# A change to a kernel

A Trainium2 kernel in raw Bass for eight cores. Each change is traced through the code before it is run; then its result is given, and at the end why.

## The inputs

From the reference program:

~~~python
D_MODEL = 1024
BATCH = 1
SEQ = 1024
DEPTH = 1
CHUNK = 64
PLE_DIM = 256
EPS = 1e-6
ATT_HEADS = 16
ATT_KV_HEADS = 4
ATT_HEAD_DIM = 64
WINDOW = 128
WINDOW_CHUNKS = WINDOW // CHUNK
REL_BUCKETS = 32
REL_MAX_DIST = 128
SSM_D_INNER = 2 * D_MODEL
SSM_HEAD_DIM = 64
SSM_HEADS = SSM_D_INNER // SSM_HEAD_DIM
SSM_GROUPS = 4
SSM_STATE = 128
SSM_CONV = 4
SSM_CONV_DIM = SSM_D_INNER + 2 * SSM_GROUPS * SSM_STATE
PEER_HEADS = 8
PEER_N_KEYS = 128
PEER_EXPERTS = PEER_N_KEYS * PEER_N_KEYS
PEER_TOPK = 16
PEER_QUERY_DIM = 256
PEER_HALF = PEER_QUERY_DIM // 2
PEER_TOKEN_BLOCK = 128
ATT_Q_W = ATT_HEADS * ATT_HEAD_DIM
ATT_KV_W = ATT_KV_HEADS * ATT_HEAD_DIM
IN_SPLITS = (ATT_Q_W, ATT_KV_W, ATT_KV_W, SSM_D_INNER, SSM_CONV_DIM, SSM_HEADS, D_MODEL, D_MODEL)
IN_WIDTH = sum(IN_SPLITS)
kernel_name = "hybrid_swa_ssd_peer_block"
~~~

The reference program's inputs, by name, type and shape, before any split over the cores:

~~~text
x: float32 [1, 1024, 1024]
p: float32 [1, 1, 1024, 256]
norm_mix_g: float32 [1, 1024]
w_in: float32 [1, 1024, 8736]
q_norm_g: float32 [1, 64]
k_norm_g: float32 [1, 64]
attn_sinks: float32 [1, 16]
rel_bias: float32 [32, 16]
conv_w: float32 [1, 4, 3072]
conv_b: float32 [1, 3072]
dt_bias: float32 [1, 32]
a_log: float32 [1, 32]
d_skip: float32 [1, 32]
ssm_norm_g: float32 [1, 2048]
w_o_attn: float32 [1, 1024, 1024]
w_o_ssm: float32 [1, 2048, 1024]
w_out: float32 [1, 1024, 1024]
norm_ffn_g: float32 [1, 1024]
w_peer_q: float32 [1, 1024, 2048]
peer_sub_keys: float32 [1, 8, 2, 128, 128]
peer_u: float32 [1, 16384, 1024]
peer_v: float32 [1, 16384, 1024]
norm_ple_g: float32 [1, 1024]
w_ple_gate: float32 [1, 1024, 1024]
w_ple: float32 [1, 256, 1024]
~~~

## The kernel

This version passes the check below. Parts that the changes do not touch are left out, as marked.

~~~python
import concourse.bass as bass
import concourse.mybir as mybir
from concourse.bass_utils import run_bass_kernel_spmd
from contextlib import ExitStack
import numpy as np
F32 = mybir.dt.float32
F32R = mybir.dt.float32r
U32 = mybir.dt.uint32
ACT = mybir.ActivationFunctionType
# ... lines 10 to 15 stand in the diff
D = 1024
KD = D // P
BLOCKS = T // P
OWN = BLOCKS - 1
EPS = 1e-6
GROUPS = 4
SSM_HEADS = 32
INNER = 2048
TAPS = 4
HEADS_PER_GROUP = SSM_HEADS // GROUPS
# ... lines 26 to 39 left out
class Links:
    def __init__(self, engine, semaphore):
        self.engine, self.semaphore, self.count = engine, semaphore, 0
    def __call__(self, *instructions):
        for instruction in instructions:
            self.count += 1
            instruction.then_inc(self.semaphore, 1)
        self.engine.wait_ge(self.semaphore, self.count)
# ... lines 48 to 52 left out
def flat(ap):
    return ap.rearrange("p a b -> p (a b)")
class Constants:
    def __init__(self, nc, ctx):
        self.identity, self.later, self.upto, self.ones = (
            ctx.enter_context(nc.sbuf_tensor("const_" + what, [P, P], F32))[:] for what in ("identity", "later", "upto", "ones"))
class Stream:
    PLACES = 4
    def __init__(self, nc, ctx):
        with nc.sbuf_tensor("split_input", [P, 2, KD, T], F32R) as split_input:
# ... lines 63 to 70 left out
    def load(self, engine, weights, c):
        engine.dma_start(flat(self.place(c)), weights[c * P:(c + 1) * P, :]).then_inc(self.arrived[c % self.PLACES], 16)
# ... lines 73 to 76 left out
    def tile(self, c, t, k):
        at = t * D + k * P
        return self.place(c)[:, at // HALF, at % HALF:at % HALF + P]
Q_HEADS, KV_HEADS, HEAD_DIM = 16, 4, 64
HEADS_PER_KV = Q_HEADS // KV_HEADS
HEAD_ORDER = (0, 2, 1, 3)
# ... lines 83 to 94 stand in the diff
TURN_B = {2: (0, 1), 5: (2,), X_AT: (5,)}
SPLIT_BEHIND = {0: 2, 1: 5, 4: X_AT} | {n - 2: n for n in range(X_AT + 1, CONV_TILES)}
def prefix_phase(nc, a, const, stream, banks, halo_h, rstd_col, y_own, bias, rel_row_dram):
    name = "prefix"
    ctx = Phase(nc)
    with ctx:
        def sb(what, shape, dt=F32):
            return ctx.enter_context(nc.sbuf_tensor(f"{name}_{what}", shape, dt))
        def ps(what, shape):
            return ctx.enter_context(nc.psum_tensor(f"{name}_{what}", shape, F32))
        def sem(what):
            return ctx.semaphore(f"{name}_{what}")
        two = range(2)
        DEPTH = 4
        h_hi, h_lo = stream.split_input[:, 0, :, :], stream.split_input[:, 1, :, :]
        staging = sb("staging", [P, DEPTH, T])
        decay = staging[:, 0:2, :].rearrange("p b (h t) -> p b h t", h=HEADS_PER_GROUP)
        x_scaled = staging[:, 2:4, :].rearrange("p b (c k) -> p b c k", c=BLOCKS)
        RAW = 3
        w_raw, w_hi, w_lo = sb("w_raw", [P, RAW, D]), sb("w_hi", [P, 2, D], F32R), sb("w_lo", [P, 2, D], F32R)
        wdt_raw, wdt_parts = sb("wdt_raw", [P, KD, SSM_HEADS]), sb("wdt_parts", [P, KD, 2 * SSM_HEADS], F32R)
        wdt_hi, wdt_lo = wdt_parts[:, :, 0:SSM_HEADS], wdt_parts[:, :, SSM_HEADS:]
        square = sb("square", [P, 2, T])
        steps_in = square[:, 0, :].rearrange("p (h t) -> p h t", h=HEADS_PER_GROUP)
        diagonal = square[:, 0, :].rearrange("p (c t) -> p c t", t=P)
        dt_rows = square[0:2 * SSM_HEADS, 1, :]
        gain = sb("gain", [P, KD])
        taps = sb("taps", [P, CONV_TILES, TAPS + 1])
        mean, aux = sb("mean", [P, BLOCKS]), sb("aux", [P, BLOCKS])
        rstd = sb("rstd", [P, T])
        padded = sb("padded", [P, T + TAPS - 1])
        square_sum = padded[:, 0:T]
# ... lines 127 to 137 stand in the diff
        valid = sb("valid", [P, BLOCKS])
        dt_bias, rate, d_skip = (sb(what, [P, SSM_HEADS]) for what in ("dt_bias", "rate", "d_skip"))
        dt = sb("dt", [P, BLOCKS, SSM_HEADS])
        work = [sb(f"work{k}", [P, BLOCKS, SSM_HEADS]) for k in range(4)]
        step = sb("step", [P, BLOCKS, SSM_HEADS])
        after = sb("after", [P, OWN, SSM_HEADS])
        weight = sb("weight", [P, BLOCKS, SSM_HEADS])
        grown = sb("grown", [P, SSM_HEADS])
        odd_banks = ps("odd_banks", [P, 2, HALF])
        turn = ps("turn", [P, 2, HALF])
        small = ps("small", [P, HALF])
        sums = ps("sums", [P, 4, P])
        turn_blocks = turn[:, :, :].rearrange("p a (c k) -> p (a c) k", k=P)
        raw_in = [sem(f"raw_in{b}") for b in range(RAW)]
        a_in = [sem(f"a_in{b}") for b in range(DEPTH)]
        (gain_in, small_in, wdt_in, taps_in, high, low, product, evacuated, convolved, silued, turned, b_kept, skipped,
         a_high, a_low, squared, added, summed, inverted, rooted, root_made, root_spread, rstd_ready, chain,
# ... lines 155 to 161 stand in the diff
                "root_made", "root_spread", "rstd_ready", "chain", "wdt_high", "wdt_split", "dt_made", "dt_rows_ready",
# ... lines 163 to 169 stand in the diff
            return TILES[n][0] == "c"
        def order(n):
            return SPLIT.index(n)
        def bank(n):
            return flat((odd_banks if n % 2 else banks)[:, :, :])
        block = ctx.enter_context(nc.Block())
        @block.sync
# ... lines 177 to 194 stand in the diff
                else:
                    sp.wait_ge(low, order(n - RAW) + 1)
                load(n)
            sp.wait_ge(rest_used, 1)
            for c in range(stream.PLACES):
                if c == stream.PLACES // 2:
                    sp.wait_ge(product, CONV_TILES)
# ... lines 202 to 231 stand in the diff
            pool.wait_ge(dt_acted, 1)
            link(pool.tensor_scalar(one_more, small_exp, 1.0, None, ALU.add))
            pool.sem_inc(dt_asked, 1)
            link(pool.tensor_scalar(rounded, one_more, -1.0, None, ALU.add))
            link(pool.tensor_scalar(lost, rounded, 0.0, None, ALU.is_equal))
            link(pool.tensor_tensor(rounded, rounded, lost, ALU.add))
            pool.sem_inc(rounded_ready, 1)
# ... lines 239 to 241 left out
            pool.wait_ge(rounded_inverted, 1)
            link(pool.tensor_tensor(small_exp, small_exp, rounded, ALU.mult))
            link(pool.tensor_tensor(lost, lost, small_exp, ALU.add))
            link(pool.tensor_scalar(raw_dt, raw_dt, 0.0, None, ALU.max))
            link(pool.tensor_tensor(dt[:], raw_dt, lost, ALU.add))
            link(pool.tensor_tensor(dt[:], dt[:], valid[:].unsqueeze(2).to_broadcast(STEPS), ALU.mult))
            link(pool.tensor_tensor(step[:], dt[:], rate[:].unsqueeze(1).to_broadcast(STEPS), ALU.mult))
            link(pool.tensor_scalar(step[:], step[:], -1.0, None, ALU.mult))
            link(pool.memset(after[:, OWN - 1, :], 0.0))
            for c in range(OWN - 2, -1, -1):
                link(pool.tensor_tensor(after[:, c, :], after[:, c + 1, :], step[:, c + 1, :], ALU.add))
            pool.sem_inc(steps_ready, 1)
        @block.tensor
        def _(pe):
            def multiply_block(n, k, w, h, start, stop):
                for half in two:
                    mm = pe.matmul(bank(n)[:, half * HALF:(half + 1) * HALF], w[:, order(n) % 2, k * P:(k + 1) * P],
                                   h[:, k, half * HALF:(half + 1) * HALF], start=start, stop=stop)
                return mm
            def multiply_input(n, k):
                multiply_block(n, k, w_hi, h_lo, k == 0, False)
                multiply_block(n, k, w_hi, h_hi, False, False)
                mm = multiply_block(n, k, w_lo, h_hi, False, k == KD - 1)
                if k == KD - 1:
                    mm.then_inc(product, 1)
            def multiply_last():
                n = CONV_TILES - 1
                pe.wait_ge(evacuated, n - 1)
                pe.wait_ge(low, order(n) + 1)
                for k in range(KD):
                    mm = multiply_block(n, k, w_hi, h_lo, k == 0, False)
                mm.then_inc(rest_used, 1)
                for k in range(KD):
                    multiply_block(n, k, w_hi, h_hi, False, False)
                    mm = multiply_block(n, k, w_lo, h_hi, False, k == KD - 1)
                mm.then_inc(product, 1)
            def keys_and_values(b, blocks=range(KD)):
                pe.wait_ge(evacuated, CONV_TILES - 1)
                stream.wait(pe, 0)
                for k in blocks:
                    pe.matmul(banks[:, b, :], halo_h[:, k, b * P:(b + 1) * P], stream.columns(0, k), start=(k == 0),
# ... lines 283 to 301 stand in the diff
                    mm = pe.matmul(turn[:, 0, c:c + 1], square_sum[:, c * P:(c + 1) * P], const.ones[:, 0:1],
                                   start=True, stop=True)
                mm.then_inc(summed, 1)
            def spread_root():
                pe.wait_ge(root_made, 1)
                for half in two:
                    mm = pe.matmul(turn[:, half, :], const.ones,
                                   diagonal[:, 4 * half:4 * half + 4, :].rearrange("p a b -> p (a b)"),
                                   start=True, stop=True)
                mm.then_inc(root_spread, 1)
            def multiply_dt():
                pe.wait_ge(wdt_split, 1)
                for k in range(KD):
                    if k == KD // 4:
                        spread_root()
                    parts = ((2 * SSM_HEADS, h_hi), (SSM_HEADS, h_lo))
                    for n_pass, (rows, h) in enumerate(parts if k < KD - 1 else parts[::-1]):
                        for half, out in enumerate((small[0:rows, :], flat(sums[0:rows, :, :]))):
                            mm = pe.matmul(out, wdt_parts[:, k, 0:rows], h[:, k, half * HALF:(half + 1) * HALF],
                                           start=(k == 0 and n_pass == 0), stop=(k == KD - 1 and n_pass == 1))
                mm.then_inc(dt_made, 1)
            def multiply(n):
# ... lines 324 to 330 stand in the diff
                    mm.then_inc(product, 1)
                    return
                pe.wait_ge(low, order(n) + 1)
                for k in range(KD):
                    multiply_input(n, k)
            def turn_tile(n):
# ... lines 337 to 341 left out
                for c in range(BLOCKS):
                    mm = pe.transpose(turn_blocks[:, c, :], conv[:, n % 3, c * P:(c + 1) * P], const.identity)
                mm.then_inc(turned, 1)
            def turn_dt():
                pe.wait_ge(dt_rows_ready, 1)
                for c in range(BLOCKS):
                    mm = pe.matmul(small[:, c * SSM_HEADS:(c + 1) * SSM_HEADS], dt_rows[:, c * P:(c + 1) * P], fold[:],
# ... lines 349 to 389 left out
            def read_state(g):
                pe.wait_ge(state_kept, TILES_PER_GROUP * (g + 1))
                pe.wait_ge(segments_read, min(2 * g + 4, 2 * GROUPS))
                pe.matmul(small[:, :], c_own[:, g, :], state[:, g % 2, :], start=True, stop=True).then_inc(off_made, 1)
            def raise_clock():
                pe.wait_ge(ones_made, 1)
# ... lines 396 to 402 stand in the diff
            multiply_dt()
            for n in range(2, CONV_TILES + 3):
                if n < CONV_TILES - 1:
                    multiply(n)
                elif n == CONV_TILES - 1:
# ... lines 408 to 430 left out
        def _(act):
            def split(n):
                act.wait_ge(raw_in[n % RAW], 16 * (n // RAW + 1))
                if order(n) >= 2:
# ... lines 435 to 458 stand in the diff
                    act.wait_ge(row_stored, 16)
                    act.activation(c_own[:, TILES[n][1], :], conv[:, n % 3, 0:P], ACT.Silu).then_inc(silued, 1)
                    return
                tile = conv[:, n % 3, :]
# ... lines 463 to 467 left out
                act.activation(b_own[:, TILES[n][1], :], tile[:, OWN * P:], ACT.Copy)
            def keep_b(n):
                act.wait_ge(turned, order(n) + 1)
                act.activation(b_nat[:, :, TILES[n][1], :], turn_blocks[:, 0:OWN, :], ACT.Copy).then_inc(b_kept, 1)
            def dt_exps():
                act.wait_ge(dt_asked, 1)
                act.activation(work[1][:], work[1][:], ACT.Exp, scale=-1.0).then_inc(dt_acted, 1)
                act.wait_ge(small_in, 64)
                act.activation(rate[:], rate[:], ACT.Exp).then_inc(dt_acted, 1)
# ... lines 477 to 479 left out
            def decays():
                act.wait_ge(steps_summed, 1)
                act.activation(flat(weight[:, 0:OWN, :]), small[:, 0:OWN * SSM_HEADS], ACT.Exp)
                act.activation(grown[:], small[:, OWN * SSM_HEADS:BLOCKS * SSM_HEADS], ACT.Exp).then_inc(decays_out, 1)
# ... lines 484 to 491 left out
            def keep_state(j):
# ... lines 493 to 496 left out
                act.activation(state[:, g % 2, k * P:(k + 1) * P], sums[:, j % 2, :], ACT.Copy).then_inc(state_kept, 1)
# ... lines 498 to 517 left out
        def _(dve):
            link = Links(dve, chain)
            def split(n):
                dve.wait_ge(high, order(n) + 1)
                dve.tensor_tensor(w_lo[:, order(n) % 2, :], w_raw[:, n % RAW, :], w_hi[:, order(n) % 2, :].bitcast(F32),
                                  ALU.subtract).then_inc(low, 1)
            def split_input():
                dve.wait_ge(gain_in, 16)
                for k in range(KD):
                    dve.wait_ge(a_high, k + 1)
# ... lines 528 to 542 stand in the diff
                dve.reciprocal(aux[:], mean[:]).then_inc(inverted, 1)
# ... lines 544 to 550 stand in the diff
                dve.wait_ge(product, n + 1)
                cols = C_COLS if is_c(n) else T
                place = padded_c[:] if is_c(n) else padded[:, TAPS - 1:]
                link(dve.tensor_tensor(place, bank(n)[:, 0:cols], rstd[:, T - cols:], ALU.mult))
                dve.sem_inc(evacuated, 1)
            def convolve(n):
# ... lines 557 to 563 left out
                source, count = (padded_c, P) if is_c(n) else (padded, T)
                out, tap = conv[:, n % 3, 0:count], taps[:, n, :]
                link(dve.tensor_scalar(out, source[:, TAPS - 1:TAPS - 1 + count], tap[:, TAPS - 1:TAPS],
                                       tap[:, TAPS:TAPS + 1], ALU.mult, ALU.add))
# ... lines 568 to 582 left out
            def ask_exps():
                dve.wait_ge(small_in, 64)
# ... lines 585 to 589 left out
            def invert_rounded():
                dve.wait_ge(rounded_ready, 1)
                dve.reciprocal(step[:], step[:]).then_inc(rounded_inverted, 1)
# ... lines 593 to 601 left out
            def spread_steps(g):
# ... lines 603 to 606 left out
                dve.tensor_tensor(steps_in, const.upto.unsqueeze(1).to_broadcast(shape),
                                  heads.unsqueeze(2).to_broadcast(shape), ALU.mult).then_inc(steps_spread, 1)
# ... lines 609 to 614 left out
            def scale_x(j):
# ... lines 616 to 621 left out
                dve.tensor_tensor(x_scaled[:, j % 2, :, :].rearrange("p c (h d) -> p c h d", h=2), split_heads,
                                  weight[:, :, heads].unsqueeze(3).to_broadcast([P, BLOCKS, 2, 64]),
                                  ALU.mult).then_inc(x_ready, 1)
                dve.tensor_tensor(skip[:, j % 2, :].rearrange("p (h d) -> p h d", h=2), split_heads[:, OWN, :, :],
                                  d_skip[:, heads].unsqueeze(2).to_broadcast([P, 2, 64]), ALU.mult).then_inc(skipped, 1)
            def start_y(j):
                dve.wait_ge(state_kept, j + 1)
                dve.wait_ge(skipped, j + 1)
                dve.tensor_tensor(y_own[:, j * P:(j + 1) * P], sums[:, 2 + j % 2, :], skip[:, j % 2, :],
                                  ALU.add).then_inc(y_started, 1)
            def add_state(g):
# ... lines 633 to 635 left out
                link(dve.tensor_tensor(from_state[:].rearrange("p (h d) -> p h d", d=64),
                                       small[:, :].rearrange("p (h d) -> p h d", d=64),
                                       grown[:, heads].unsqueeze(2).to_broadcast(shape), ALU.mult))
                dve.sem_inc(off_added, 1)
                dve.wait_ge(y_started, TILES_PER_GROUP * (g + 1))
                out = y_own[:, g * HALF:(g + 1) * HALF]
# ... lines 642 to 661 stand in the diff
                if n == 2:
                    ask_exps()
                if n == 3:
                    invert_rounded()
                if n == X_AT - 1:
# ... lines 667 to 686 left out
OUTPUTS = [("kv", (0,)), ("kv", (0,)), ("q", (1,)), ("q", (2,)), ("z", (3,)), ("z", (4,)), ("z", (5,)), ("z", (6,)),
# ... lines 688 to 694 left out
PEER_HEADS = 8
GATE_CHUNK = QUERY_CHUNK + PEER_HEADS // 2
TOP = 16
# ... lines 698 to 700 left out
class ExpertInputs:
    def __init__(self, nc, ctx, halo_h):
        def sb(what, shape):
            return ctx.enter_context(nc.sbuf_tensor("experts_" + what, shape, F32))
# ... lines 705 to 709 left out
    def load(self, engine, a):
        loads = ((self.keys, a["peer_keys"]), (self.count, a["count"]), (self.ffn_gain, a["norm_ffn_g"]),
                 (self.ple_gain, a["norm_ple_g"]), (self.gain_row, a["ffn_gain_row"].partition_broadcast(P)),
                 (self.p_t, a["p_t"]))
        for dst, source in loads:
            engine.dma_start(dst[:], source).then_inc(self.arrived, 16)
        self.all = 16 * (len(loads) + 1)
    def load_embedding(self, engine, a):
        engine.dma_start(flat(self.w_ple), a["w_ple"]).then_inc(self.arrived, 16)
def mix_phase(nc, a, const, stream, banks, experts, halo_h, rstd_col, y, bias, x1, mixed, x_t):
    name = "mix"
    ctx = Phase(nc)
    with ctx:
        def sb(what, shape, dt=F32):
            return ctx.enter_context(nc.sbuf_tensor(f"{name}_{what}", shape, dt))
        def ps(what, shape):
            return ctx.enter_context(nc.psum_tensor(f"{name}_{what}", shape, F32))
        def sem(what):
            return ctx.semaphore(f"{name}_{what}")
        with nc.sbuf_tensor("mix_high", [P, 2, KD, HALF], F32R) as high_place:
            high = high_place[:]
# ... lines 731 to 778 left out
        def wait_used(engine, c):
            if c in FIRST_OF_TWO:
                engine.wait_ge(first_used, FIRST_OF_TWO.index(c) + 1)
            else:
                engine.wait_ge(product, made(last_use[c]))
# ... lines 784 to 792 left out
        def made(o):
# ... lines 794 to 796 left out
        def _(sp):
            sp.dma_start(sink[:], a["attn_sinks"].partition_broadcast(P)).then_inc(small_in, 16)
            for dst, what in ((qk_gain, "qk_norm_g"), (y_gain, "ssm_norm_g")):
                sp.dma_start(dst[:], a[what]).then_inc(small_in, 16)
            for c in range(stream.PLACES, GATE_CHUNK):
                if c > stream.PLACES:
                    wait_used(sp, c - stream.PLACES)
                if c == QUERY_CHUNK:
                    sp.wait_ge(product, made(BY_ACT - 1))
                    sp.dma_start(x_own[:], a["x_own"]).then_inc(x_own_in, 16)
# ... lines 807 to 811 left out
        def _(pe):
            def output(o, blocks=range(KD)):
# ... lines 814 to 825 left out
                mm.then_inc(product, 1)
            def output_split(o, blocks):
                kind, chunks = OUTPUTS[o]
# ... lines 829 to 831 left out
                for i, c in enumerate(chunks):
                    if kind == "os":
                        pe.wait_ge(turn_kept, QK_ROUNDS + Y_ROUNDS // 2 * (i + 1))
                    for k in blocks:
# ... lines 836 to 838 left out
                        at, w_high = i * KD + k, high_part(c, k // (KD // 2))[:, k % (KD // 2), :]
# ... lines 840 to 844 left out
                if blocks[-1] == KD - 1:
                    mm.then_inc(product, 1)
# ... lines 847 to 871 left out
            def scores(s):
# ... lines 873 to 875 left out
                for h in range(HEADS_PER_KV):
                    head = HEADS_PER_KV * s + HEAD_ORDER[h]
                    at = HEAD_DIM * (head % 2)
# ... lines 879 to 947 left out
        def _(act):
            own = rstd_col[:, OWN:OWN + 1]
            def take(o):
                if o >= MADE_BEFORE:
                    act.wait_ge(product, made(o))
                kind = OUTPUTS[o][0]
                source = banks[:, o % 2, :]
                if kind == "kv":
                    root = rstd_col[:, OWN - 1 + o:OWN + o]
                    at = Q_HEADS + KV_HEADS * o
                    act.activation(flat(qk[:, at:at + KV_HEADS, :]), source[:, 0:HALF // 2], ACT.Copy, scale=root)
                    act.activation(v[:, o, :], source[:, HALF // 2:], ACT.Copy, scale=root).then_inc(act_taken, 1)
                elif kind == "q":
                    heads = flat(qk[:, 8 * (o - 2):8 * (o - 1), :])
                    act.activation(heads, source, ACT.Copy, scale=own).then_inc(act_taken, 1)
                elif kind == "z":
                    act.activation(z[:, (o - 4) * HALF:(o - 3) * HALF], source, ACT.Silu, scale=own).then_inc(act_taken, 1)
                else:
                    branch_of, half = divmod(o - 8, 2)
                    act.activation(gates[:, branch_of, half * HALF:(half + 1) * HALF], source, ACT.Sigmoid,
                                   scale=own).then_inc(act_taken, 1)
            def norm_qk():
                act.wait_ge(act_taken, 4)
                act.activation(square[:], flat(qk[:]), ACT.Square).then_inc(qk_squared, 1)
                act.wait_ge(qk_inverted, 1)
                act.activation(head_root[:], head_aux[:], ACT.Sqrt).then_inc(qk_rooted, 1)
            def keep_round(r):
                act.wait_ge(turned, r + 1)
                if r < 2:
                    act.activation(q_t[:, 4 * r:4 * r + 4, ::-1], turn_bank(r), ACT.Copy,
                                   scale=qk_gain[:, 0:1]).then_inc(turn_kept, 1)
                elif r < QK_ROUNDS:
                    at = (r - 2) * P
                    act.activation(k_t[:, :, at:at + P], turn_bank(r), ACT.Copy,
                                   scale=qk_gain[:, 1:2]).then_inc(turn_kept, 1)
# ... lines 983 to 987 left out
                else:
                    at = 4 * (r - QK_ROUNDS - Y_ROUNDS)
                    act.activation(mixed_hi[:, at:at + 4, :], turn_bank(r), ACT.Copy).then_inc(high_kept, 1)
            def split(c):
                stream.wait(act, c)
                if c == 11:
                    act.wait_ge(qk_normed, 1)
                    act.wait_ge(turned, QK_ROUNDS)
                elif c == 12:
                    act.wait_ge(y_squared, 1)
                    act.wait_ge(scores_made, KV_HEADS)
                else:
                    before = [b for b in SPLITS if b < c and HIGH_PLACE[b] == HIGH_PLACE[c]]
                    if before:
                        wait_used(act, before[-1])
                for half in range(2):
                    act.activation(high_part(c, half), stream.place(c)[:, HALVES[half], :], ACT.Copy).then_inc(high_made, 1)
            def split_own():
                act.activation(own_hi, halo_h[:, :, P:], ACT.Copy).then_inc(own_high, 1)
# ... lines 1007 to 1017 left out
            def keep_probs(s):
# ... lines 1019 to 1021 left out
                act.activation(prob_t[:, :, :, :], t_acc[:, :, :, :], ACT.Copy).then_inc(probs_kept, 1)
# ... lines 1023 to 1043 left out
            act.wait_ge(small_in, 16 * SMALL)
# ... lines 1045 to 1073 left out
        def _(dve):
# ... lines 1075 to 1094 left out
            def tops(s):
# ... lines 1096 to 1099 left out
                dve.scalar_tensor_tensor(out=score[:, b, :, :], in0=s_acc[:, :, 0:KEYS_SEEN], scalar=HEAD_DIM ** -0.5,
                                         in1=bias[:, heads, :], op0=ALU.mult, op1=ALU.add).then_inc(scaled, 1)
# ... lines 1102 to 1121 left out
            def keep_rest(r):
# ... lines 1123 to 1128 left out
                else:
                    at = 4 * (r - QK_ROUNDS - Y_ROUNDS)
# ... lines 1131 to 1133 left out
            def split(c, halves=(0, 1)):
                for i in halves:
                    half = HALVES[i]
                    dve.wait_ge(high_made, 2 * SPLITS.index(c) + i + 1)
                    dve.tensor_tensor(stream.rest(c)[:, half, :], stream.place(c)[:, half, :],
                                      high_part(c, i).bitcast(F32), ALU.subtract).then_inc(rest_made, 1)
            def split_own():
                dve.wait_ge(own_high, 1)
                dve.tensor_tensor(own_lo, halo_h[:, :, P:], own_hi.bitcast(F32), ALU.subtract).then_inc(own_split, 1)
# ... lines 1143 to 1155 left out
            def take(o):
                dve.wait_ge(product, made(o))
                kind, half = OUTPUTS[o][0], o % 2
# ... lines 1159 to 1162 left out
                elif kind == "oa":
# ... lines 1164 to 1166 left out
                    dve.tensor_tensor(mixed[:, part], mixed[:, part], branch[:, part], ALU.add).then_inc(mixed_ready, 1)
                else:
                    dve.wait_ge(x_own_in, 16)
                    dve.tensor_tensor(x1[:, part], banks[:, o % 2, :], x_own[:, part], ALU.add).then_inc(x1_made, 1)
            dve.memset(prob[:, :, :, 0:HALO], 0.0).then_inc(zeroed, 1)
# ... lines 1172 to 1181 left out
            dve.wait_ge(small_in, 16 * SMALL)
# ... lines 1183 to 1226 left out
SLOTS = PEER_HEADS * TOP
LOWEST = -3e38
def peer_phase(nc, a, const, stream, gate_acc, experts, x1, x_t, x_parts, x2, out_dram, stored):
    name = "peer"
    ctx = Phase(nc)
    with ctx:
        def sb(what, shape, dt=F32):
            return ctx.enter_context(nc.sbuf_tensor(f"{name}_{what}", shape, dt))
        def ps(what, shape):
            return ctx.enter_context(nc.psum_tensor(f"{name}_{what}", shape, F32))
        def sem(what):
            return ctx.semaphore(f"{name}_{what}")
# ... lines 1239 to 1257 left out
        gate, denom, scale = sb("gate", [P, SLOTS]), sb("denom", [P, PEER_HEADS]), sb("scale", [P, PEER_HEADS])
# ... lines 1259 to 1280 left out
        def _(sp):
            for c in (GATE_CHUNK, GATE_CHUNK + 1):
                sp.wait_ge(queried, 2 * (c - stream.PLACES - QUERY_CHUNK) + 2)
                stream.load(sp, a["w_stream"], c)
            for half in two:
                sp.wait_ge(finished, half + 1)
                part_cols = slice(half * HALF, (half + 1) * HALF)
                sp.dma_start(out_dram[:, part_cols], gated[:, part_cols]).then_inc(stored, 16)
            sp.wait_ge(stored, 32)
# ... lines 1290 to 1377 left out
        def _(act):
# ... lines 1379 to 1385 left out
            for head in range(PEER_HEADS):
# ... lines 1387 to 1389 left out
                act.activation(query[:, head % 2, :, :], query_acc[:, head % 2, :, :], ACT.Copy).then_inc(query_kept, 1)
# ... lines 1391 to 1393 left out
                act.activation(score[:, head, :, :], score_acc[:, head % 2, :, :], ACT.Copy,
                               scale=root[:, 0:1]).then_inc(score_kept, 1)
            for n, slots in enumerate(ROUNDS):
                first, end = slots[0], slots[-1] + 1
                if first == 2 * TOP:
                    act.wait_ge(ple_made, 1)
                    act.activation(ple[:], flat(gate_acc[:, :, :]), ACT.Copy).then_inc(ple_kept, 1)
# ... lines 1401 to 1408 left out
                for slot in slots:
                    if slot >= DIAGONALS:
                        act.wait_ge(multiplied, slot - DIAGONALS + 1)
                    act.activation(diagonal[:, slot % DIAGONALS, :], const.identity, ACT.Copy,
                                   scale=active[:, slot:slot + 1]).then_inc(diagonal_made, 1)
                if n in PIECES:
# ... lines 1415 to 1418 left out
                    act.activation(gate_high[half][:, blocks, :], stream.place(GATE_CHUNK + half)[:, blocks, :],
                                   ACT.Copy).then_inc(gate_split, 1)
            for part in two:
                blocks = slice(part * KD // 2, (part + 1) * KD // 2)
                act.wait_ge(turn_kept, part + 1)
                act.activation(x_hi[:, blocks, :], x_t[:, blocks, :], ACT.Copy).then_inc(x_high, 1)
# ... lines 1425 to 1431 left out
            for half in two:
                act.wait_ge(gate_made, half + 1)
                part_cols = slice(half * HALF, (half + 1) * HALF)
                act.activation(gated[:, part_cols], gate_acc[:, half, :], ACT.Sigmoid, scale=root[:, 1:2]).then_inc(opened, 1)
        @block.vector
        def _(dve):
# ... lines 1438 to 1467 left out
            def find(head, at, end):
# ... lines 1469 to 1478 left out
                dve.tensor_copy(expert[:, head * TOP + at:head * TOP + end], expert_f[:, ranks]).then_inc(routed, 1)
# ... lines 1480 to 1508 left out
            for n, slots in enumerate(ROUNDS):
                head, at = divmod(slots[0], TOP)
# ... lines 1511 to 1523 left out
            for half in two:
                dve.wait_ge(summed, half + 1)
                part_cols = slice(half * HALF, (half + 1) * HALF)
                dve.tensor_tensor(x2[:, part_cols], x1[:, part_cols], expert_acc[:, half, :], ALU.add).then_inc(x2_made, 1)
            for half in two:
                dve.wait_ge(turned, half + 1)
                blocks = slice(half * KD // 2, (half + 1) * KD // 2)
                gains = experts.ple_gain[:, blocks].unsqueeze(2).to_broadcast([P, KD // 2, P])
                dve.tensor_tensor(x_t[:, blocks, :], turn[:, blocks, :], gains, ALU.mult).then_inc(turn_kept, 1)
            for half in two:
                blocks = slice(half * KD // 2, (half + 1) * KD // 2)
                dve.wait_ge(x_high, half + 1)
                dve.tensor_tensor(x_lo[:, blocks, :], x_t[:, blocks, :], x_hi[:, blocks, :].bitcast(F32), ALU.subtract
# ... lines 1537 to 1541 left out
            refine_root(dve, link, mean[:, 1:2], root[:, 1:2], aux[:, 1:2])
            dve.sem_inc(x2_root_ready, 1)
            for half in two:
                part_cols = slice(half * HALF, (half + 1) * HALF)
                dve.wait_ge(opened, half + 1)
# ... lines 1547 to 1553 stand in the diff
    c["fold"] = np.tile(np.eye(SSM_HEADS, dtype=np.float32), (2, 1))
    at = np.arange(P)
    c["later"] = (at[:, None] > at[None, :]).astype(np.float32)
    c["upto"] = (at[:, None] <= at[None, :]).astype(np.float32)
    rel = np.arange(REL_COUNT) - (REL_COUNT - P)
    near = np.abs(rel)
    far = 8 + sum((rel * rel >= 64 * 2 ** q).astype(np.int64) for q in range(1, 8))
    bucket = np.where(rel > 0, 16, 0) + np.where(near < 8, near, far)
    c["bucket_onehot"] = (np.arange(REL_BUCKETS)[:, None] == bucket[None, :]).astype(np.float32)
# ... lines 1563 to 1575 stand in the diff
        const = Constants(nc, ctx)
        stored = ctx.enter_context(nc.semaphore("stored"))
        y = sb("y", [P, INNER])
        x1, x2 = y[:, 0:D], y[:, D:]
        stream = Stream(nc, ctx)
        halo_h, rstd_col = sb("halo_h", [P, KD, HALO_COLS]), sb("rstd_col", [P, BLOCKS])
        with nc.sbuf_tensor("x_parts", [P, 2, KD, P], F32R) as x_parts_place:
            x_parts = x_parts_place[:]
        bias = sb("bias", [P, Q_HEADS, KEYS_SEEN])
        banks = ctx.enter_context(nc.psum_tensor("banks", [P, 2, HALF], F32))
        prefix_phase(nc, a, const, stream, banks, halo_h, rstd_col, y, bias, rel_row)
        experts, x_t = ExpertInputs(nc, ctx, halo_h), sb("x_t", [P, KD, P])
        mix_phase(nc, a, const, stream, banks, experts, halo_h, rstd_col, y, bias, x1, x2, x_t)
        peer_phase(nc, a, const, stream, banks, experts, x1, x_t, x_parts, x2, out, stored)
# ... lines 1590 to 1602 left out
def shared_arrays(i):
# ... lines 1604 to 1612 left out
    return {
# ... lines 1614 to 1625 left out
        "qk_norm_g": np.stack([np.tile(one["q_norm_g"], 2), np.tile(one["k_norm_g"], 2)], axis=1),
# ... lines 1627 to 1654 left out
~~~

## The check

Each version is built for the chip and then run in the instruction-level simulator with its race detector on. The run must end, and the outputs must be finite and agree with the reference within bounds. A version can fail by a data race, a semaphore race, a deadlock, NaN or inf, wrong values, a read of memory that it has not written, or a refusal by the build. The simulator fills memory that was never written with NaN and refuses most reads of bytes that still belong to an earlier tile.

## Change 1, to the kernel above

~~~diff
--- before.py
+++ after.py
@@ -10,6 +10,7 @@
 ALU = mybir.AluOpType
 AX = mybir.AxisListType
 CORES = 8
+NEGATIVE = -1e30
 P = 128
 T = 1024
 HALF = 512
@@ -83,12 +84,13 @@
 HALO = 64
 KEYS_SEEN = HALO + P
 REL_COUNT = KEYS_SEEN + P - 1
+ROW_COLS = REL_COUNT + P - 1
 REL_BUCKETS = 32
 TILES = [("b", 0), ("b", 1), ("b", 2), ("c", 0), ("c", 1), ("b", 3), ("c", 2), ("c", 3)] + [("x", j) for j in range(X_TILES)]
 X_AT = 2 * GROUPS
 CONV_TILES = len(TILES)
 SPLIT = [n for n, (kind, _) in enumerate(TILES) if kind != "c"]
-WARM_UP = 24
+WARM_UP = 28
 EVACUATE_NEXT = {2: 2, 5: 1}
 C_COLS = P + TAPS - 1
 HALO_COLS = 2 * P
@@ -127,11 +129,12 @@
         padded_c = sb("padded_c", [P, C_COLS])
         conv = sb("conv", [P, 3, T])
         b_nat = sb("b_nat", [P, OWN, GROUPS, P])
-        mask, fold = sb("mask", [P, KEYS_SEEN]), sb("fold", [2 * SSM_HEADS, SSM_HEADS])
+        fold, unseen_place = sb("fold", [2 * SSM_HEADS, SSM_HEADS]), sb("unseen", [Q_HEADS, 1])
+        unseen = unseen_place[:]
         rel_bias = sb("rel_bias", [REL_BUCKETS, Q_HEADS])
         b_own, c_own = sb("b_own", [P, GROUPS, P]), sb("c_own", [P, GROUPS, P])
         causal_cb = sb("causal_cb", [P, GROUPS, P])
-        onehot, rel_row = flat(causal_cb[0:REL_BUCKETS, :, :])[:, 0:REL_COUNT], flat(c_own[0:Q_HEADS, :, :])[:, 0:REL_COUNT]
+        onehot, rel_row = flat(causal_cb[0:REL_BUCKETS, :, :])[:, 0:REL_COUNT], flat(c_own[0:Q_HEADS, :, :])[:, 0:ROW_COLS]
         state = sb("state", [P, 2, HALF])
         from_state = sb("from_state", [P, HALF])
         skip = sb("skip", [P, 2, P])
@@ -155,7 +158,7 @@
          wdt_high, wdt_split, dt_made, dt_rows_ready, dt_turned, dt_asked, dt_acted, steps_ready, steps_summed, decays_out,
          weight_ready, cb_made, cb_ready, steps_spread, segments_made, segments_read, decay_ready, x_ready,
          state_kept, within_made, y_started, off_made, off_added, rel_small_in, const_in, row_made, row_ready, row_stored, rel_in,
-         halo_made, rest_used, ones_made, pool_chain, rounded_ready, rounded_inverted) = (
+         halo_in, halo_made, rest_used, ones_made, pool_chain, rounded_ready, rounded_inverted) = (
             sem(s) for s in (
                 "gain_in", "small_in", "wdt_in", "taps_in", "high", "low", "product", "evacuated", "convolved", "silued",
                 "turned", "b_kept", "skipped", "a_high", "a_low", "squared", "added", "summed", "inverted", "rooted",
@@ -163,7 +166,7 @@
                 "dt_turned", "dt_asked", "dt_acted", "steps_ready", "steps_summed", "decays_out", "weight_ready", "cb_made",
                 "cb_ready", "steps_spread", "segments_made", "segments_read", "decay_ready", "x_ready",
                 "state_kept", "within_made", "y_started", "off_made", "off_added", "rel_small_in", "const_in", "row_made", "row_ready",
-                "row_stored", "rel_in", "halo_made", "rest_used", "ones_made", "pool_chain", "rounded_ready", "rounded_inverted"))
+                "row_stored", "rel_in", "halo_in", "halo_made", "rest_used", "ones_made", "pool_chain", "rounded_ready", "rounded_inverted"))
         STEPS = [P, BLOCKS, SSM_HEADS]
         raw_dt, small_exp, one_more, log = (w[:] for w in work)
         def is_c(n):
@@ -177,18 +180,17 @@
         def _(sp):
             def load(n):
                 sp.dma_start(w_raw[:, n % RAW, :], a["w_xbc"][n * P:(n + 1) * P, :]).then_inc(raw_in[n % RAW], 16)
-            load(0)
             for k in range(KD):
                 if k >= DEPTH:
                     sp.wait_ge(a_low, k - DEPTH + 1)
                     sp.wait_ge(squared, k - DEPTH + 1)
-                    sp.wait_ge(halo_made, k - DEPTH + 1)
                 sp.dma_start(staging[:, k % DEPTH, :], a["x_t"][k * P:(k + 1) * P, :]).then_inc(a_in[k % DEPTH], 16)
-                if k == 0:
-                    load(1)
-                if k == 1:
+                if k < 2:
+                    load(k)
+                if k == DEPTH:
                     sp.dma_start(flat(wdt_raw[:]), a["w_dt"]).then_inc(wdt_in, 16)
             load(2)
+            sp.dma_start(halo_h[:], a["x_t"].rearrange("(k p) t -> p k t", p=P)[:, :, T - HALO_COLS:]).then_inc(halo_in, 16)
             for n in range(RAW, CONV_TILES):
                 if is_c(n - RAW):
                     sp.wait_ge(product, n - RAW + 1)
@@ -202,30 +204,25 @@
                 stream.load(sp, a["w_stream"], c)
         @block.gpsimd
         def _(pool):
-            pool.dma_start(gain[:], a["norm_mix_g"]).then_inc(gain_in, 16)
-            for dst, what in ((rel_bias[:], "rel_bias"), (onehot, "bucket_onehot")):
+            for dst, what in ((rel_bias[:], "rel_bias"), (onehot, "bucket_onehot"), (unseen, "unseen")):
                 pool.dma_start(dst, a[what]).then_inc(rel_small_in, 16)
-            for dst, what in ((const.identity, "identity"), (const.later, "later"), (const.upto, "upto"),
-                              (fold[:], "fold"), (mask[:], "band_mask")):
+            pool.wait_ge(a_in[DEPTH - 1], 32)
+            for dst, what in ((const.identity, "identity"), (const.later, "later"), (const.upto, "upto"), (fold[:], "fold")):
                 pool.dma_start(dst, a[what]).then_inc(const_in, 16)
-            pool.wait_ge(gain_in, 16)
-            for k in range(KD):
-                pool.wait_ge(a_in[k % DEPTH], 16 * (k // DEPTH + 1))
-                pool.tensor_scalar(halo_h[:, k, :], staging[:, k % DEPTH, T - HALO_COLS:], gain[:, k:k + 1], None,
-                                   ALU.mult).then_inc(halo_made, 1)
-                if k == 1:
-                    pool.dma_start(taps[:], a["conv"]).then_inc(taps_in, 16)
-                    for dst, what in ((dt_bias, "dt_bias"), (rate, "a_log"), (d_skip, "d_skip")):
-                        pool.dma_start(dst[:], a[what].partition_broadcast(P)).then_inc(small_in, 16)
-                    pool.dma_start(valid[:], a["valid"]).then_inc(small_in, 16)
-            pool.wait_ge(row_ready, 1)
+            pool.dma_start(taps[:], a["conv"]).then_inc(taps_in, 16)
+            for dst, what in ((dt_bias, "dt_bias"), (rate, "a_log"), (d_skip, "d_skip")):
+                pool.dma_start(dst[:], a[what].partition_broadcast(P)).then_inc(small_in, 16)
+            pool.dma_start(valid[:], a["valid"]).then_inc(small_in, 16)
+            pool.memset(bias[0:HALO, :, 0:HALO], NEGATIVE)
+            pool.wait_ge(row_ready, 2)
             pool.dma_start(rel_row_dram, rel_row).then_inc(row_stored, 16)
             pool.wait_ge(row_stored, 16)
-            toeplitz = bass.AP(rel_row_dram.tensor, 0, [[1, P], [REL_COUNT, Q_HEADS], [1, KEYS_SEEN]])
-            pool.dma_start(bias[:], toeplitz).then_inc(rel_in, 16)
-            pool.wait_ge(rel_in, 16)
-            pool.wait_ge(const_in, 80)
-            pool.tensor_tensor(bias[:], bias[:], mask[:].unsqueeze(1).to_broadcast([P, Q_HEADS, KEYS_SEEN]), ALU.add)
+            near = bass.AP(rel_row_dram.tensor, HALO, [[1, P], [ROW_COLS, Q_HEADS], [1, KEYS_SEEN - HALO]])
+            pool.dma_start(bias[:, :, HALO:], near).then_inc(rel_in, 16)
+            halo = bass.AP(rel_row_dram.tensor, REL_COUNT, [[1, HALO], [ROW_COLS, Q_HEADS], [1, HALO]])
+            pool.dma_start(bias[HALO:, :, 0:HALO], halo).then_inc(rel_in, 16)
+            pool.wait_ge(rel_in, 32)
+            pool.memset(bias[HALO:, :, P:], NEGATIVE)
             link = Links(pool, pool_chain)
             rounded, lost = step[:], dt[:]
             pool.wait_ge(small_in, 64)
@@ -283,19 +280,26 @@
                               stop=(k == KD - 1))
             def multiply_as_it_comes():
                 lag = 2
-                pe.wait_ge(low, 1)
                 for k in range(KD + lag):
                     if k < KD:
+                        if k == 0:
+                            pe.wait_ge(high, 1)
+                        pe.wait_ge(a_high, k + 1)
+                        multiply_block(0, k, w_hi, h_hi, k == 0, False)
                         pe.wait_ge(a_low, k + 1)
-                        multiply_input(0, k)
+                        multiply_block(0, k, w_hi, h_lo, False, False)
+                        if k == 0:
+                            pe.wait_ge(low, 1)
+                        mm = multiply_block(0, k, w_lo, h_hi, False, k == KD - 1)
+                        if k == KD - 1:
+                            mm.then_inc(product, 1)
                     if k == KD:
-                        sum_squares()
+                        rel_rows()
                     if k == lag:
                         pe.wait_ge(low, 2)
-                    if k == 1:
-                        rel_rows()
                     if k >= lag:
                         multiply_input(1, k - lag)
+                sum_squares()
             def sum_squares():
                 pe.wait_ge(added, KD - 1)
                 for c in range(BLOCKS):
@@ -324,7 +328,7 @@
                 pe.wait_ge(evacuated, n - 1)
                 if is_c(n):
                     pe.wait_ge(raw_in[n % RAW], 16 * (n // RAW + 1))
-                    pe.wait_ge(halo_made, KD)
+                    pe.wait_ge(halo_made, 1)
                     for k in range(KD):
                         mm = pe.matmul(bank(n)[:, 0:C_COLS], w_raw[:, n % RAW, k * P:(k + 1) * P],
                                        halo_h[:, k, HALO_COLS - C_COLS:], start=(k == 0), stop=(k == KD - 1))
@@ -396,7 +400,7 @@
                 for _ in range(WARM_UP):
                     pe.matmul(turn[:, 0, 0:P], const.ones, const.ones, start=True, stop=True)
             def rel_rows():
-                pe.wait_ge(rel_small_in, 32)
+                pe.wait_ge(rel_small_in, 48)
                 pe.matmul(small[0:Q_HEADS, 0:REL_COUNT], rel_bias[:], onehot, start=True, stop=True).then_inc(row_made, 1)
             raise_clock()
             multiply_as_it_comes()
@@ -435,24 +439,30 @@
                     act.wait_ge(product, SPLIT[order(n) - 2] + 1)
                 act.activation(w_hi[:, order(n) % 2, :], w_raw[:, n % RAW, :], ACT.Copy).then_inc(high, 1)
             def start():
-                split(0)
+                act.dma_start(gain[:], a["norm_mix_g"]).then_inc(gain_in, 16)
+                act.wait_ge(ones_made, 1)
+                act.activation(rstd_col[:], const.ones[:, 0:BLOCKS], ACT.Copy)
                 act.wait_ge(gain_in, 16)
                 for k in range(KD):
                     act.wait_ge(a_in[k % DEPTH], 16 * (k // DEPTH + 1))
                     part, g = staging[:, k % DEPTH, :], gain[:, k:k + 1]
                     act.activation(h_hi[:, k, :], part, ACT.Copy, scale=g).then_inc(a_high, 1)
+                    if k < 2:
+                        split(k)
                     if k >= 3:
                         act.wait_ge(added, k - 2)
                     act.activation(square_sum if k == 0 else square[:, k % 2, :], part, ACT.Square).then_inc(squared, 1)
-                    if k == 1:
-                        split(1)
                 act.wait_ge(wdt_in, 16)
                 act.activation(wdt_hi, wdt_raw[:], ACT.Copy).then_inc(wdt_high, 1)
                 act.wait_ge(inverted, 1)
                 act.activation(rstd_col[:], aux[:], ACT.Sqrt).then_inc(rooted, 1)
+                split(2)
                 act.wait_ge(root_spread, 1)
                 act.activation(rstd[:], flat(turn[:, :, :]), ACT.Copy).then_inc(rstd_ready, 1)
-                split(2)
+                act.wait_ge(halo_in, 16)
+                for k in range(KD):
+                    made = act.activation(halo_h[:, k, :], halo_h[:, k, :], ACT.Copy, scale=gain[:, k:k + 1])
+                made.then_inc(halo_made, 1)
             def silu(n):
                 act.wait_ge(convolved, n + 1)
                 if is_c(n):
@@ -528,15 +538,13 @@
                     dve.scalar_tensor_tensor(out=h_lo[:, k, :], in0=staging[:, k % DEPTH, :], scalar=gain[:, k:k + 1],
                                              in1=h_hi[:, k, :].bitcast(F32), op0=ALU.mult, op1=ALU.subtract
                                              ).then_inc(a_low, 1)
+                    if k < 2:
+                        split(k)
                     if k >= 1:
                         dve.wait_ge(squared, k + 1)
                         if k >= 2:
                             dve.wait_ge(added, k - 1)
                         dve.tensor_tensor(square_sum, square_sum, square[:, k % 2, :], ALU.add).then_inc(added, 1)
-                    if k == 1:
-                        split(1)
-                    if k == 2:
-                        make_rel_row()
             def norm():
                 dve.wait_ge(summed, 1)
                 link(dve.tensor_scalar(mean[:], turn[:, 0, 0:BLOCKS], 1.0 / D, EPS, ALU.mult, ALU.add))
@@ -544,7 +552,7 @@
                 dve.wait_ge(rooted, 1)
                 refine_root(dve, link, mean[:], rstd_col[:], aux[:])
                 shape = [P, BLOCKS, P]
-                dve.wait_ge(const_in, 80)
+                dve.wait_ge(const_in, 64)
                 dve.tensor_tensor(diagonal, const.identity.unsqueeze(1).to_broadcast(shape),
                                   rstd_col[:].unsqueeze(2).to_broadcast(shape), ALU.mult).then_inc(root_made, 1)
             def evacuate(n):
@@ -642,20 +650,24 @@
                 dve.tensor_tensor(out, out, from_state[:], ALU.add)
             def make_rel_row():
                 dve.wait_ge(row_made, 1)
-                dve.tensor_copy(rel_row, small[0:Q_HEADS, 0:REL_COUNT]).then_inc(row_ready, 1)
+                dve.wait_ge(rel_small_in, 48)
+                dve.tensor_copy(rel_row[:, 0:REL_COUNT], small[0:Q_HEADS, 0:REL_COUNT]).then_inc(row_ready, 1)
+                dve.tensor_scalar(rel_row[:, REL_COUNT:], small[0:Q_HEADS, HALO:HALO + P - 1], unseen, None,
+                                  ALU.add).then_inc(row_ready, 1)
             dve.memset(const.ones, 1.0).then_inc(ones_made, 1)
-            split(0)
             split_input()
             dve.wait_ge(wdt_high, 1)
             dve.tensor_tensor(wdt_lo, wdt_raw[:], wdt_hi.bitcast(F32), ALU.subtract).then_inc(wdt_split, 1)
+            make_rel_row()
             norm()
+            split(2)
             dve.memset(padded[:, 0:TAPS - 1], 0.0)
             dve.wait_ge(taps_in, 16)
             dve.wait_ge(rstd_ready, 1)
             for n in range(CONV_TILES + 3):
                 if n < CONV_TILES:
                     convolve(n)
-                if n in SPLIT_BEHIND:
+                if n > 0 and n in SPLIT_BEHIND:
                     split(SPLIT_BEHIND[n])
                 if n == 1:
                     keep_dt_rows()
@@ -1547,7 +1559,6 @@
                 dve.wait_ge(ple_kept, 1)
                 link(dve.tensor_tensor(gated[:, part_cols], gated[:, part_cols], ple[:, part_cols], ALU.mult))
                 dve.tensor_tensor(gated[:, part_cols], gated[:, part_cols], x2[:, part_cols], ALU.add).then_inc(finished, 1)
-NEGATIVE = -1e30
 def shape_constants():
     c = {}
     c["identity"] = np.eye(P, dtype=np.float32)
@@ -1563,13 +1574,10 @@
     c["count"] = np.broadcast_to(np.arange(TOP, dtype=np.float32), (P, TOP)).copy()
     return c
 def core_constants(core):
-    at = np.arange(P)
-    age = np.arange(KEYS_SEEN)[None, :] // HALO - (at // HALO)[:, None]
-    seen = ((age == 0) | (age == 1)) & ((core > 0) | (np.arange(KEYS_SEEN)[None, :] >= HALO))
     valid = np.broadcast_to(np.arange(BLOCKS)[None, :] >= OWN - core, (P, BLOCKS))
-    return {"band_mask": np.where(seen, 0.0, NEGATIVE).astype(np.float32)[::-1], "valid": valid.astype(np.float32)}
+    return {"unseen": np.full((Q_HEADS, 1), 0.0 if core > 0 else NEGATIVE, np.float32), "valid": valid.astype(np.float32)}
 def build_layer(nc, a, out):
-    rel_row = nc.dram_tensor("scratch_rel_row", (Q_HEADS, REL_COUNT), F32, kind="Internal").ap()
+    rel_row = nc.dram_tensor("scratch_rel_row", (Q_HEADS, ROW_COLS), F32, kind="Internal").ap()
     with ExitStack() as ctx:
         def sb(what, shape):
             return ctx.enter_context(nc.sbuf_tensor(what, shape, F32))
~~~

### Trace

1. Hunks in order.
- `NEGATIVE` moves to the top.
- `ROW_COLS` is new and `WARM_UP` becomes 28.
- `mask` is dropped, `unseen` [16,1] is added, and `rel_row` widens inside `c_own`.
- Semaphore `halo_in` is added.
- SP: `load(k)` now follows each of the first two staging loads, the `halo_made` wait is gone, wdt loads at k==4, and a DMA fills `halo_h`.
- Pool: the gain load and halo multiplies go, constants wait on `a_in[3]`, and bias is built by two memsets and two DMAs.
- PE: `multiply_as_it_comes` is reordered, `rel_rows` moves to k==KD, `sum_squares` comes after the loop, and `halo_made` is waited at 1.
- ACT: it loads gain, writes `rstd_col` early, moves its splits and scales `halo_h`.
- DVE: splits 0 and 1 move into the loop, `make_rel_row` moves behind `wdt_split`, `split(2)` follows `norm()`, and `const_in` is waited at 64.
- Host: `unseen` replaces `band_mask`, and the scratch row grows.

2. Sizes. REL_COUNT = 192+127 = 319 and ROW_COLS = 319+127 = 446. `flat(c_own)` has 4*128 = 512 columns, so the row fits. The second write reads `small[0:16, 64:191]`, 127 columns, and writes `rel_row[:, 319:446]`, 127 columns. DVE may read one PSUM input; `unseen` is a pointer scalar in SBUF, loaded under `rel_small_in`. Three DMAs make 48, the value both readers wait for.

3. Does the new bias equal the old? The old value was row[p+j] plus a reversed mask. For p<64 (query half 1), j in 64..191 is seen; for p>=64, j in 0..127 is. The first memset covers p<64, j<64; the last covers p>=64, j>=128. `near` starts at 64, so element j reads row 64+p+(j-64) = p+j, at most 318. `halo` reads 319+(p-64)+j, which holds small[64+p-64+j] = small[p+j] plus `unseen`; its greatest offset is 319+126 = 445. Core 0 gets -1e30 there. The overlap between the `near` DMA and the last memset is closed by `pool.wait_ge(rel_in, 32)`. The values agree.

4. Staging reuse. At k=4 SP waits `a_low` 1 and `squared` 1. Readers of slot 0 are ACT's `h_hi` (a_low implies a_high), ACT's square and DVE's `h_lo`. Pool no longer reads staging, so the removed wait had no remaining reader. At k=7 it waits for 4 and 4, which cover slot 3.

5. Can the pool's `a_in[3] >= 32` starve someone? It needs the k=7 load, which needs `a_low` and `squared` of 4. Those need gain (ACT's own DMA), staging and `added`. DVE's `split(0)` and `split(1)` need `high` 1 and 2, which ACT gives after `a_high` at k=0 and k=1 from raw loads 0 and 1. None uses the pool constants. PE at k==KD needs `rel_small_in` 48, issued before that wait. No cycle here.

6. PE first trips. k=0: `high` 1, `a_high` 1, h_hi with start; `a_low` 1, h_lo; `low` 1, w_lo. k=2: `low` 2, then tile 1 block 0. k=7 stops tile 0 and gives product 1. At k=8 come `rel_rows()` and tile 1 block 6; at k=9, block 7 and product 2. The start flag sits on the first matmul of each bank, so the accumulation is sound.

7. `split(2)`: slot 0 of `w_hi` is rewritten after ACT waits for product SPLIT[0]+1 = 1, behind PE's and DVE's readers of tile 0. DVE waits `high` 3 and then writes `w_lo` slot 0, ordered through ACT. ACT reaches it after `rooted`, DVE after `norm()`; neither waits on the other backwards. `n > 0` only skips DVE's old n=0 call. SP's load 5 waits `low` 3 and is served.

8. Halo: SP's one DMA gives `halo_in` 16; ACT scales eight blocks in place and increments on the last. The Trainium skill's PSUM page states that the ScalarE queue is strict FIFO, so the last increment stands behind the others. PE tile 3 waits `halo_made` 1. The early write of `rstd_col` reads `const.ones` after `ones_made`; the later Sqrt waits `inverted`, which is behind many ACT increments. `const_in`: four DMAs give 64.

9. Moved reader of `small`. Writer: `pe.matmul(small[0:Q_HEADS, 0:REL_COUNT], ...).then_inc(row_made, 1)`. Readers: `dve.tensor_copy(rel_row[:, 0:REL_COUNT], small...)` and the `tensor_scalar`, both after `row_made`. Next writer of `small` on PE: `multiply_dt()`, which is called straight after `multiply_as_it_comes()` and whose first matmul goes to `small[0:64, :]` with start. What holds it behind the DVE reads?

10. Its only wait is `pe.wait_ge(wdt_split, 1)`. DVE's order is now
`dve.tensor_tensor(wdt_lo, ...).then_inc(wdt_split, 1)`, then `make_rel_row()`, then `norm()`.
The increment stands before the reads. Before the change, `make_rel_row()` ran inside `split_input` at k==2, so `wdt_split` covered it; that cover is lost.

11. Does another PE wait stand between? After `rel_rows`, PE runs tile 1 blocks 6 and 7 (waits already met), and then `sum_squares` waits `added` 7, which DVE gives before `wdt_split`. `row_ready` goes only to the pool. `spread_root` waits `root_made`, given after `make_rel_row`, but runs at k == KD//4 = 2, when k=0 and k=1 have already written `small`. So the matmuls of k=0 and k=1 and DVE's two reads are unordered: same bank, quadrant 0, PE write against DVE read, on overlapping columns 0..318. Timing may usually let DVE go first, since about a dozen matmuls and the row sums lie between, but no semaphore guarantees it. The PSUM page asks for a guard per bank and quadrant.

12. Remaining: `turn` is written by the warm-up, then the sums, in PE order; `norm` reads it after `summed`, and `spread_root` follows `root_made`. `c_own` tiles wait `row_stored`. These places are clean.

13. Weighing: the bias rewrite's values, the halo move and the split reordering hold. No printed wait ends in a cycle; some waits on `const_in` may lie in omitted lines. The one fault found is the unordered reuse of `small` by `multiply_dt` against `make_rel_row`. A race detector following semaphore order should report it before any value is compared, so a data race is forecast.

Verdict before the run: it fails with a data race (chance of passing: 5 in 100).

### Result

The version failed with a data race.

~~~text
PsumBankConflict: PSUM bank conflict (core 0): PE WRITE(prefix_small) and the earlier DVE READ(prefix_small) both use PSUM bank 6, partitions 0-31, and nothing orders them: the earlier instruction is DVE instruction #21 and engine PE is only synchronized with DVE instructions through #19.
Prior Instruction I-2078 : DVE TensorScalarPtr out=[dt.float32@prefix_c_own_set+319:[[512, 16], [1, 127]]] in=[dt.float32@prefix_small_set+64:[[512, 16], [1, 127]], dt.float32@prefix_unseen_set:[[1, 16], [1, 1]]] op0=AluOpType.add reverse0=False op1=AluOpType.bypass reverse1=False apply_transpose=False is_tensor_scalar_addr=False is_scalar_tensor_tensor=False is_tensor_tensor_scan=False negate_second_output=False  update:S[prefix_row_ready]++1
Current Instruction I-343 :  PE Matmult out=[dt.float32@prefix_small_set:[[512, 64], [1, 512]]] in=[dt.float32r@split_input_set:[[16384, 128], [1, 512]], dt.float32r@prefix_wdt_parts_set:[[512, 128], [1, 64]]] start_tensor_calc=True stop_tensor_calc=False tile_size=(128, 64) tile_position=(0, 0) 
~~~

## Why change 1 failed

Another version passed the same check. Against the failing version:

~~~diff
--- before.py
+++ after.py
@@ -213,7 +213,8 @@
             for dst, what in ((dt_bias, "dt_bias"), (rate, "a_log"), (d_skip, "d_skip")):
                 pool.dma_start(dst[:], a[what].partition_broadcast(P)).then_inc(small_in, 16)
             pool.dma_start(valid[:], a["valid"]).then_inc(small_in, 16)
-            pool.memset(bias[0:HALO, :, 0:HALO], NEGATIVE)
+            link = Links(pool, pool_chain)
+            link(pool.memset(bias[0:HALO, :, 0:HALO], NEGATIVE))
             pool.wait_ge(row_ready, 2)
             pool.dma_start(rel_row_dram, rel_row).then_inc(row_stored, 16)
             pool.wait_ge(row_stored, 16)
@@ -222,8 +223,7 @@
             halo = bass.AP(rel_row_dram.tensor, REL_COUNT, [[1, HALO], [ROW_COLS, Q_HEADS], [1, HALO]])
             pool.dma_start(bias[HALO:, :, 0:HALO], halo).then_inc(rel_in, 16)
             pool.wait_ge(rel_in, 32)
-            pool.memset(bias[HALO:, :, P:], NEGATIVE)
-            link = Links(pool, pool_chain)
+            link(pool.memset(bias[HALO:, :, P:], NEGATIVE))
             rounded, lost = step[:], dt[:]
             pool.wait_ge(small_in, 64)
             pool.wait_ge(dt_acted, 1)
@@ -293,7 +293,7 @@
                         mm = multiply_block(0, k, w_lo, h_hi, False, k == KD - 1)
                         if k == KD - 1:
                             mm.then_inc(product, 1)
-                    if k == KD:
+                    if k == KD - 2:
                         rel_rows()
                     if k == lag:
                         pe.wait_ge(low, 2)
@@ -315,6 +315,7 @@
                 mm.then_inc(root_spread, 1)
             def multiply_dt():
                 pe.wait_ge(wdt_split, 1)
+                pe.wait_ge(row_ready, 2)
                 for k in range(KD):
                     if k == KD // 4:
                         spread_root()
~~~

The moved `make_rel_row()` lost its cover. DVE now issues `dve.tensor_tensor(wdt_lo, ...).then_inc(wdt_split, 1)` first, and only then its two reads of `small`. The second read, `dve.tensor_scalar(rel_row[:, REL_COUNT:], small[0:Q_HEADS, HALO:HALO + P - 1], ...)`, is the message's DVE #21 (I-2078). PE's `multiply_dt()` waits only for `wdt_split` before its k=0 matmul writes `small[0:64, :]` with start (I-343). The message says PE is synchronized with DVE through #19, so neither read is covered; #19 is the `wdt_lo` subtraction: the `const.ones` memset, the 17 instructions of `split_input()` (eight `h_lo`, two splits, seven sums) and then `wdt_lo` make 19, and the two reads are #20 and #21. `spread_root()` would wait for later DVE work, but it runs at k == 2, behind the k=0 and k=1 writes.

The deciding rule comes from the PSUM page and the message agrees: two engines' accesses to one bank and quadrant need a semaphore between them, reads included.

The added `pe.wait_ge(row_ready, 2)` cures it, because both DVE reads increment `row_ready`. Moving `rel_rows()` to `KD - 2` only makes the row earlier and orders nothing by itself. The repair also puts the pool's two `bias` memsets under `link`; they touch neither `small` nor PE, so they have no part in the reported fault.

A chip would be exposed too: nothing holds PE back. If the accesses overlap, the page gives `PSUM_COLLISION` and wrong read data, and a late read would take dt products as bias. Whether the timing reaches that was not run.

The trace in hindsight. Steps 9 to 11 decided it: they name the reader, the early `wdt_split` and the too-late `spread_root`, and the message confirms the pair, bank sharing and partitions 0-31. Recounted: `added` reaches 7; twelve tile-1 matmuls and eight row sums separate `rel_rows` from `multiply_dt`.

Step 1 is false in "splits 0 and 1 move into the loop": only `split(0)` enters it; `split(1)` was already there at k == 1 and moved ahead of the `added` sum.

Step 13 leaves `const_in` waits in omitted lines open; that rested on unseen code, and the passing version, which leaves the four loads of `const_in` as they were, met no deadlock in the simulator. The trace named no second fault.

To carry over. When a PSUM read moves behind the increment that the bank's next writer waits for, list every wait of that writer before its first write and check that one proves the last moved read complete, as an increment on that read itself does; a wait placed further down its loop does not cover the first trips.
